# A change to a kernel

A Trainium2 kernel in Tile for eight cores. Each change is traced through the code before it is run; then its result is given, and at the end why.

## The inputs

From the reference program:

~~~python
D_MODEL = 1024
BATCH = 1
SEQ = 1024
DEPTH = 2
DEC_BATCH = 1
DEC_SEQ = 1024
PAST_LEN = 128
N_GROUPS = 4
GROUP_W = D_MODEL // N_GROUPS
HEAD_DIM = 64
CONV_A_W = 3
MLA_HEADS = GROUP_W // HEAD_DIM
MLA_NOPE = 64
MLA_ROPE = 32
MLA_V = GROUP_W // MLA_HEADS
MLA_Q_RANK = 3 * D_MODEL // 16
MLA_KV_RANK = D_MODEL // 8
ROPE_THETA = 10000.0
CONV_C_W = 31
SWA_HEADS = GROUP_W // HEAD_DIM
SWA_KV_HEADS = 2
SWA_G = SWA_HEADS // SWA_KV_HEADS
WINDOW = 128
BLOCK = 128
N_BUCKETS = 32
MAX_DIST = 128
EPS = 1e-6
NEG = -1e30
IN_SIZES = (
    GROUP_W, GROUP_W, GROUP_W, GROUP_W,
    MLA_Q_RANK, MLA_KV_RANK, MLA_ROPE, GROUP_W,
    GROUP_W, GROUP_W, GROUP_W,
    SWA_HEADS * HEAD_DIM, SWA_KV_HEADS * HEAD_DIM,
    SWA_KV_HEADS * HEAD_DIM, GROUP_W,
)
IN_WIDTH = sum(IN_SIZES)
kernel_name = "hybrid_parallel_group_encoder"
_drawn_inputs = setup_float32
def setup_float32(seed: int = 0) -> dict:
    key = jax.random.key(0)
    ks = jax.random.split(key, 20)
    f = jnp.float32
    nrm = lambda k, shape, sc: jax.random.normal(k, shape, f) * sc
    return {
        "x_prompt": jax.random.normal(ks[0], (BATCH, SEQ, D_MODEL), f),
        "x_sample": jax.random.normal(ks[1], (DEC_BATCH, DEC_SEQ, D_MODEL), f),
        "g_pre": 1.0 + nrm(ks[2], (DEPTH, D_MODEL), 0.01),
        "g_post": 1.0 + nrm(ks[3], (DEPTH, D_MODEL), 0.01),
        "w_in": nrm(ks[4], (DEPTH, D_MODEL, IN_WIDTH), D_MODEL ** -0.5),
        "w_out": nrm(ks[5], (DEPTH, N_GROUPS * GROUP_W, D_MODEL), (N_GROUPS * GROUP_W) ** -0.5),
        "conv_a_w": nrm(ks[6], (DEPTH, CONV_A_W, GROUP_W), CONV_A_W ** -0.5),
        "conv_a_b": nrm(ks[7], (DEPTH, GROUP_W), 0.01),
        "mla_g_q": 1.0 + nrm(ks[8], (DEPTH, MLA_Q_RANK), 0.01),
        "mla_w_q_up": nrm(ks[9], (DEPTH, MLA_Q_RANK, MLA_HEADS * (MLA_NOPE + MLA_ROPE)), MLA_Q_RANK ** -0.5),
        "mla_g_kv": 1.0 + nrm(ks[10], (DEPTH, MLA_KV_RANK), 0.01),
        "mla_w_kv_up": nrm(ks[11], (DEPTH, MLA_KV_RANK, MLA_HEADS * (MLA_NOPE + MLA_V)), MLA_KV_RANK ** -0.5),
        "conf_w_dw": nrm(ks[12], (DEPTH, CONV_C_W, GROUP_W), CONV_C_W ** -0.5),
        "conf_b_dw": nrm(ks[13], (DEPTH, GROUP_W), 0.01),
        "conf_ln_g": 1.0 + nrm(ks[14], (DEPTH, GROUP_W), 0.01),
        "conf_ln_b": nrm(ks[15], (DEPTH, GROUP_W), 0.01),
        "conf_w_pw": nrm(ks[16], (DEPTH, GROUP_W, GROUP_W), GROUP_W ** -0.5),
        "swa_sink": nrm(ks[17], (DEPTH, SWA_HEADS), 0.5),
        "rel_bias": nrm(ks[18], (N_BUCKETS, SWA_HEADS), 0.5),
    }
def setup_float32(seed=0):
    import zlib
    import numpy as np
    out = dict(_drawn_inputs(seed))
    spreads = {}
    factors = {'g_post': 5.161,
     'conv_a_b': 5.527,
     'mla_g_q': 8.0,
     'mla_g_kv': 8.0,
     'conf_b_dw': 4.748,
     'conf_ln_g': 7.963,
     'conf_ln_b': 8.0,
     'swa_sink': 64.0}
    for name, (base, spread) in spreads.items():
        noise = np.random.default_rng([zlib.crc32(name.encode()), seed]).standard_normal(out[name].shape)
        drawn = base * np.exp(spread * noise) if base else spread * noise
        out[name] = __import__('jax').numpy.asarray(drawn.astype(out[name].dtype))
    for name, factor in factors.items():
        out[name] = (out[name] * factor).astype(out[name].dtype)
    return out
def setup_inputs():
    return {k: jnp.asarray(v).astype(jnp.bfloat16) for k, v in setup_float32(0).items()}
~~~

## The kernel

This version passes the check below. Parts that the changes do not touch are left out, as marked.

~~~python
import math
import numpy as np
import ml_dtypes
import concourse.bass as bass
from concourse import mybir
dt = mybir.dt
F32, F32R, F16, BF16 = dt.float32, dt.float32r, dt.float16, dt.bfloat16
AF = mybir.ActivationFunctionType
OP = mybir.AluOpType
AX = mybir.AxisListType
GROUPS = [list(range(8))]
D = 1024
NK = 8
EPS = 1e-6
NEG = -1e30
QS = 96.0 ** -0.5
AB, AC, AH, AG = 0, 256, 512, 768
BQ, BG = 1024, 1376
CVA, CVB, CG = 1632, 1888, 2144
DQ, DK, DV, DG = 2400, 2656, 2784, 2912
R_DW, R_DWB, R_LNG, R_LNB, R_CAW, R_CAB = 0, 62, 64, 66, 68, 74
WARM = 60
M_LO, M_KT, M_V, M_UE, M_AE, M_SZ = 256, 512, 768, 1024, 1084, 1088
def input_shard_spec():
    rows = ("core_b", "hbm")
    return {"x_prompt": (None, rows, None), "x_sample": (None, rows, None)}
def _t5_buckets(rel):
    half, max_exact = 16, 8
    n = np.abs(rel)
    large = max_exact + (np.log(np.maximum(n, 1) / max_exact) / math.log(128 / max_exact) * (half - max_exact)).astype(np.int32)
    large = np.minimum(large, half - 1)
    return (rel > 0).astype(np.int32) * half + np.where(n < max_exact, n, large).astype(np.int32)
def _tables():
# ... lines 34 to 38 left out
    for b in range(4):
# ... lines 40 to 42 left out
        qt[b, :, 0] = np.tile(c2, (4, 1)) * QS
        qt[b, :, 1] = np.tile(s2, (4, 1)) * QS
# ... lines 45 to 50 left out
        left, right = c % 4 != 0, c % 4 != 3
# ... lines 52 to 61 left out
def kernel(tc, ins, outs):
    nc = tc.nc
    V, S, G, T, SP = nc.vector, nc.scalar, nc.gpsimd, nc.tensor, nc.sync
    NOSYNC = mybir.DependencyInfo(mybir.DependencyClass.NoSync, mybir.DependencyReason.DATA)
    first = {}
    def mm(out, lhsT, rhs, bank, start=False, stop=False):
        key = id(bank)
        is_first = key not in first
        i = T.matmul(out, lhsT, rhs, start=is_first, stop=stop, skip_group_check=True)
        if is_first:
            first[key] = (i, bank)
        else:
            tc.add_manual_dep(i.ins, first[key][0].ins.name, NOSYNC, reason="bank start")
        return i
# ... lines 76 to 82 left out
    btab = nc.dram_tensor("btab", [4, 512], BF16)
    spid = SP.partition_id()
    vpid = V.partition_id()
    base = (vpid // 4) * 4
    left = (vpid + 7) % 8
    right = (vpid + 1) % 8
    with tc.sbuf_pool(name="c", bufs=1) as cp, tc.sbuf_pool(name="w", bufs=1) as wp, \
            tc.sbuf_pool(name="r", bufs=2) as rp, tc.psum_pool(name="ps", bufs=3) as pp:
        def bank(tag="p"):
            return pp.tile([128, 512], F32, name="b" + tag, tag=tag, bufs={"p": 3, "s": 3, "o": 2}[tag])
        wcols = {}
        def load_w(l, name, lo, n, eng):
            if n == 256:
                t = wp.tile([128, NK, n], BF16, name="wcol", tag="wcol", bufs=6)
            else:
                t = wp.tile([128, NK, n], BF16, name="w_" + name)
            eng.dma_start(t[:], ins["w_in"][l, :, lo:lo + n].rearrange("(k p) n -> p k n", p=128))
            wcols[name] = t
        GROUPS_W = [("B", BQ, 352), ("Dkv", DK, 256), ("Cvb", CVB, 256), ("Cva", CVA, 256), ("Ah", AH, 256), ("Ac", AC, 256),
                    ("Dq", DQ, 256), ("Ag", AG, 256), ("Ab", AB, 256), ("Dg", DG, 256), ("Cg", CG, 256), ("Bg", BG, 256)]
        xr = cp.tile([128, 2, D], F32, name="xr")
        xb = rp.tile([128, 2, D], BF16, name="xb", tag="hL", bufs=1)
        idf = cp.tile([128, 128], F32, name="idf")
        stA = cp.tile([12, 256], BF16, name="stA")
        stB = rp.tile([76, 256], BF16, name="stB", tag="cv", bufs=1)
        V.memset(stA[:], 0.0)
        for t in range(2):
            SP.dma_start(xb[:, t], ins["x_prompt"][0, t * 128:(t + 1) * 128], cond=1 - spid // 4)
            SP.dma_start(xb[:, t], ins["x_sample"][0, t * 128:(t + 1) * 128], cond=spid // 4)
        S.dma_start(idf[:], id_d[:, :])
        S.dma_start(stA[0:8], ins["g_pre"][:, :].rearrange("l (r c) -> (l r) c", c=256))
        G.dma_start(stA[8:10, 0:192], ins["mla_g_q"][:, :])
        G.dma_start(stA[10:12, 0:128], ins["mla_g_kv"][:, :])
        load_w(0, "B", BQ, 352, SP)
        G.dma_start(stB[R_DW:R_DW + 62], ins["conf_w_dw"][:, :, :].rearrange("l k c -> (l k) c"))
        G.dma_start(stB[R_DWB:R_DWB + 2], ins["conf_b_dw"][:, :])
# ... lines 119 to 122 left out
        ktab = cp.tile([128, 2, 2, 32], F32, name="ktab")
        qtab = cp.tile([128, 2, 256], F32, name="qtab")
        msk = cp.tile([128, 4], F32, name="msk")
        b4 = spid % 4
        SP.dma_start(ktab[:], kt_d[bass.ds(b4, 1)].rearrange("o p t c d -> p (o t) c d"))
        load_w(0, *GROUPS_W[1], SP)
        SP.dma_start(msk[:], mask_d[bass.ds(spid, 1)].rearrange("o p c -> p (o c)"))
        SP.dma_start(qtab[:], qt_d[bass.ds(b4, 1)].rearrange("o p c q -> p (o c) q"))
        onesb = cp.tile([128, 128], BF16, name="onesb")
        V.memset(onesb[:], 1.0)
# ... lines 133 to 135 left out
        onesc = cp.tile([128, 128], BF16, name="onesc")
        V.memset(onesc[:], 1.0 / 256)
        mhalf = cp.tile([128, 8], F32, name="mhalf")
        V.memset(mhalf[:], -0.5)
        act0 = cp.tile([128, 1], F32, name="act0")
        S.activation(act0[:], mhalf[:, 0:1], AF.Tanh)
        ss = [rp.tile([128, 2], F32, name="ss") for t in range(2)]
        for t in range(2):
            junk = rp.tile([128, D], BF16, name="junk", tag="tm")
            S.activation(junk[:], xb[:, t], AF.Square, scale=1.0 / 32, accum_out=ss[t][:, 0:1])
            V.memset(ss[t][:, 1:2], 0.0)
            V.tensor_copy(xr[:, t], xb[:, t])
        idb = cp.tile([128, 128], BF16, name="idb")
        V.tensor_copy(idb[:], idf[:])
        PA = cp.tile([128, 2, 12], F32, name="PA")
        b = bank()
# ... lines 152 to 154 left out
        idr = cp.tile([128, 128], F32R, name="idr")
        id16 = cp.tile([128, 128], F16, name="id16")
        msg = cp.tile([128, M_SZ], F16, name="msg")
        kTx = cp.tile([128, 512], F16, name="kTx")
        vpd = cp.tile([128, 4, 2, 192], F16, name="vpd")
        qpad = cp.tile([128, 4, 256], F16, name="qpad")
        ux = cp.tile([128, 2, 286], F16, name="ux")
        wx = cp.tile([128, 2, 258], F32, name="wx")
        Kt = cp.tile([128, 4, 1024], F32R, name="Kt")
        Qt = cp.tile([128, 4, 256], F32R, name="Qt")
        Vt = cp.tile([128, 8, 4, 128], F16, name="Vt")
        mz = cp.tile([128, 2, 4, 32], F32R, name="mz")
        PT = cp.tile([128, 2, 76], F32, name="PT")
        PTh = cp.tile([128, 2, 76], F32, name="PTh")
        sinkb = cp.tile([128, 8], BF16, name="sinkb")
        rb = cp.tile([33, 4], BF16, name="rb")
        oh = rp.tile([33, 512], BF16, name="oh", tag="a1")
        bsb = rp.tile([4, 512], BF16, name="bsb", tag="a1")
        anti = rp.tile([128, 128], BF16, name="anti", tag="zh")
        bias = cp.tile([128, 2, 4, 384], BF16, name="bias")
        hank = rp.tile([128, 4, 384], BF16, name="hank", tag="Gk", bufs=1)
        sinks = cp.tile([128, 2, 2, 4], F32, name="sinks")
        def late_setup():
            b = bank()
            for c in range(2):
                mm(b[:, c * 76:(c + 1) * 76], stB[:, c * 128:(c + 1) * 128], idb[0:76, 0:76], b)
            V.tensor_copy(PT[:].rearrange("p c r -> p (c r)"), b[:, 0:152])
            V.tensor_scalar(PTh[:], PT[:], 0.5, None, OP.mult)
            V.tensor_copy(idr[:], idf[:])
            V.tensor_copy(id16[:], idf[:])
            b = bank()
            mm(b[0:4, :], rb[:], oh[:], b)
            V.tensor_copy(bsb[:], b[0:4, :])
            S.dma_start(btab[:, :], bsb[:])
            S.dma_start(hank[:], bass.AP(btab, 0, [[1, 128], [512, 4], [1, 384]]))
            for t in range(2):
                V.tensor_copy(sinks[:, :, t, :], sinkb[:].rearrange("p (l h) -> p l h", l=2))
        def bias_setup():
            for h in range(4):
                tb = bank()
                mm(tb[:, 0:384], anti[:], hank[:, h], tb)
                S.copy(bias[:, 0, h], tb[:, 0:384])
                G.tensor_copy(bias[:, 1, h], bias[:, 0, h])
            G.tensor_scalar(bias[:, 0, :, 0:128], bias[:, 0, :, 0:128], msk[:, 2:3], 0.0, OP.add, OP.add)
            G.tensor_scalar(bias[:, 1, :, 256:384], bias[:, 1, :, 256:384], msk[:, 3:4], 0.0, OP.add, OP.add)
        def pow_half(v, n, name):
            o = rp.tile([128, n], F32, name=name)
            i = G.tensor_tensor(o[:], v, mhalf[:, 0:n], OP.pow)
            return o, i
        hT = hL = None
        for l in range(2):
            for nme, lo, n in GROUPS_W[2 if l == 0 else 0:6]:
                load_w(l, nme, lo, n, SP)
            qu = wp.tile([128, 2, 384], BF16, name="qu")
# ... lines 209 to 211 left out
            kvu = wp.tile([128, 512], BF16, name="kvu")
            SP.dma_start(kvu[:], ins["mla_w_kv_up"][l])
            for nme, lo, n in GROUPS_W[6:]:
                load_w(l, nme, lo, n, SP)
            wpw = wp.tile([128, 2, 256], BF16, name="wpw")
            SP.dma_start(wpw[:], ins["conf_w_pw"][l].rearrange("(k p) n -> p k n", p=128))
            gpost = wp.tile([128, D], BF16, name="gpost")
            SP.dma_start(gpost[:], ins["g_post"][l:l + 1, :].broadcast_to([128, D]))
            wout = wp.tile([128, NK, D], BF16, name="wout")
            SP.dma_start(wout[:], ins["w_out"][l].rearrange("(k p) n -> p k n", p=128))
            W = dict(wcols)
            if l == 0:
                S.dma_start(rb[0:32], ins["rel_bias"][:, :])
                S.dma_start(oh[:], oh_d[:, :])
                S.dma_start(anti[:], anti_d[:, :])
                S.dma_start(sinkb[:], ins["swa_sink"][:, :].rearrange("l h -> (l h)").unsqueeze(0).broadcast_to([128, 8]))
                V.memset(rb[32:33], 1.0)
                G.memset(vpd[:], 0.0)
                G.memset(qpad[:], 0.0)
            hT = rp.tile([128, NK, 256], F16, name="hT", bufs=1)
            hL = rp.tile([128, NK, 256], F16, name="hL", tag="hL", bufs=1)
            for t in range(2):
                ts = slice(t * 128, (t + 1) * 128)
                v = rp.tile([128, 1], F32, name="vpre")
                V.tensor_scalar(v[:], ss[t][:, 0:1], ss[t][:, 1:2], EPS, OP.add, OP.add)
                rstd, _ = pow_half(v[:], 1, "rstd")
                d = rp.tile([128, 128], F32, name="dgx")
                V.tensor_scalar(d[:], idf[:], rstd[:], None, OP.mult)
                for kq in range(2):
                    b = bank()
                    for j in range(4):
                        k = kq * 4 + j
                        mm(b[:, j * 128:(j + 1) * 128], xr[:, t, k * 128:(k + 1) * 128], d[:], b)
                    for j in range(4):
                        k = kq * 4 + j
                        g = PA[:, k % 2, l * 4 + k // 2:l * 4 + k // 2 + 1]
                        S.activation(hT[:, k, ts], b[:, j * 128:(j + 1) * 128], AF.Copy, scale=g)
                        V.scalar_tensor_tensor(hL[:, k, ts], b[:, j * 128:(j + 1) * 128], g, hT[:, k, ts], OP.mult, OP.subtract)
            qA = rp.tile([128, 2, 256], F16, name="qA", bufs=1)
            qB = rp.tile([128, 256], F16, name="qB", bufs=1)
            krm = rp.tile([96, 256], F32, name="krm", bufs=1)
# ... lines 253 to 256 left out
            for t in range(2):
# ... lines 258 to 263 left out
                s2 = rp.tile([128, 2], F32, name="s2")
                jk = rp.tile([128, 192], F16, name="jk")
                S.activation(jk[:], b[:, 0:192], AF.Square, scale=192.0 ** -0.5, accum_out=s2[:, 0:1])
                S.activation(jk[:, 0:128], b[:, 192:320], AF.Square, scale=128.0 ** -0.5, accum_out=s2[:, 1:2])
                v2 = rp.tile([128, 2], F32, name="v2")
                V.tensor_scalar(v2[:], s2[:], EPS, None, OP.add)
                r2, _ = pow_half(v2[:], 2, "r2")
                nb = rp.tile([128, 352], F32, name="nb", tag="tm")
                ra = rp.tile([128, 32], F32, name="ra")
                rb2 = rp.tile([128, 32], F32, name="rb2")
# ... lines 274 to 280 left out
            def proj2(w, b):
                for c in range(2):
                    for k in range(NK):
                        mm(b[:, c * 256:(c + 1) * 256], w[:, k, c * 128:(c + 1) * 128], hT[:, k], b)
# ... lines 285 to 293 left out
            for t in range(2):
# ... lines 295 to 303 left out
                S.activation(qA[:, 0, ts], tb[:, 0:128], AF.Copy, scale=gqa)
                V.scalar_tensor_tensor(qA[:, 1, ts], tb[:, 0:128], gqa, qA[:, 0, ts], OP.mult, OP.subtract)
                S.activation(qB[0:64, ts], tb[0:64, 128:256], AF.Copy, scale=gqb)
                V.scalar_tensor_tensor(qB[64:128, ts], tb[0:64, 128:256], gqb, qB[0:64, ts], OP.mult, OP.subtract)
            b = bank()
            proj2(W["Cvb"], b)
            th = rp.tile([128, 512], F16, name="th", tag="th")
            S.activation(th[:], b[:], AF.Tanh, scale=0.5)
            b = bank()
            proj2(W["Cva"], b)
# ... lines 314 to 319 left out
            ahs = rp.tile([128, 512], F32, name="ahs", tag="tm")
# ... lines 321 to 324 left out
            aev = msg[:, M_AE:M_AE + 4].rearrange("p (c e) -> p c e", c=2)
            V.tensor_copy(aev[:, :, 0:1], wx[:, :, 1:2])
            V.tensor_copy(aev[:, :, 1:2], wx[:, :, 256:257])
            Gt = rp.tile([128, 8, M_SZ], F16, name="Gt", tag="gather", bufs=1)
            if l == 0:
                late_setup()
                bias_setup()
            Gk = rp.tile([96, 8, 256], F32, name="Gk", tag="Gk", bufs=1)
            with tc.collective(replica_groups=GROUPS, shared_outs=[Gt[:], Gk[64:96]], sems=1) as cc:
                (recv,) = cc.sems
                cc.remote_dma_broadcast_einops(Gk[64:96], krm[64:96], remote_sem=recv, repeat="R p f -> S p R f")
                cc.remote_dma_broadcast_einops(Gt[:], msg[:], remote_sem=recv, repeat="R p f -> S p R f")
                cc.wait_inc(recv, 32, acquire=[Gt[:], Gk[64:96]])
            gates = {}
            def gate(name):
                b = bank()
                proj2(W[name], b)
                th = rp.tile([128, 512], F16, name="th", tag="th")
                S.activation(th[:], b[:], AF.Tanh, scale=0.5)
                g = rp.tile([128, 512], F16, name="g_" + name, bufs=1)
                V.scalar_tensor_tensor(g[:], th[:], 1.0, b[:], OP.add, OP.mult)
                gates[name] = g
            def qproj(out, lhs, b):
                mm(out, lhs(0), qA[:, 0], b)
                mm(out, lhs(0), qA[:, 1], b)
                mm(out, lhs(1), qB[:], b)
            qsw = wp.tile([128, 2, 4, 32], BF16, name="qsw")
            qu4 = qu[:].rearrange("p k (h c) -> p k h c", h=4)
            qun = wp.tile([128, 2, 4, 64], BF16, name="qun")
            qur = wp.tile([128, 2, 4, 32], BF16, name="qur")
            kvn = wp.tile([128, 4, 64], BF16, name="kvn")
# ... lines 356 to 358 left out
            for kk in range(2):
                V.tensor_scalar(qsw[:, kk, :, 0:16], qu4[:, kk, :, 80:96], -1.0, None, OP.mult)
                V.tensor_copy(qsw[:, kk, :, 16:32], qu4[:, kk, :, 64:80])
            if l == 0:
                G.memset(Qt[96:128].bitcast(F32), 0.0)
                G.memset(Kt[96:128].bitcast(F32), 0.0)
                G.memset(Kt[96:97].bitcast(F32), 1.0)
                G.memset(mz[:].bitcast(F32), 0.0)
                G.memset(Vt[:], 1.0)
# ... lines 368 to 376 left out
            rq1 = rp.tile([128, 256], F32, name="rq1", tag="tm")
            rq2 = rp.tile([128, 256], F32, name="rq2", tag="tm")
# ... lines 379 to 392 left out
            abg = rp.tile([128, 512], F16, name="abg", bufs=1)
            V.tensor_tensor(abg[:], b[:], gates["Ag"][:], OP.mult)
            gate("Dg")
            gate("Cg")
            gate("Bg")
            V.tensor_copy(kTx[:, 0:128], Gt[:, bass.ds(left, 1), M_KT + 128:M_KT + 256].rearrange("p o c -> p (o c)"))
            V.tensor_copy(kTx[:, 384:512], Gt[:, bass.ds(right, 1), M_KT:M_KT + 128].rearrange("p o c -> p (o c)"))
            kvs = rp.tile([128, 4, 512], F16, name="kvs", tag="hL", bufs=1)
            V.tensor_copy(kvs[:], Gt[:, bass.ds(base, 4), 0:512])
            V.tensor_scalar(ux[:, :, 0:15], Gt[:, bass.ds(left, 1), M_UE:M_UE + 60].rearrange("p o (c e) -> p (o c) e", c=2)[:, :, 15:30], msk[:, 0:1], None, OP.mult)
            V.tensor_scalar(ux[:, :, 271:286], Gt[:, bass.ds(right, 1), M_UE:M_UE + 60].rearrange("p o (c e) -> p (o c) e", c=2)[:, :, 0:15], msk[:, 1:2], None, OP.mult)
            for h in range(4):
                (V if h % 2 else V).tensor_copy(Kt[64:96, h].rearrange("p (s q) -> p s q", s=4), Gk[64:96, bass.ds(base, 4), :])
            V.tensor_copy(vpd[:, 0, :, 64:128], Gt[:, bass.ds(left, 1), M_V + 128:M_V + 256].rearrange("p o (g c) -> p (o g) c", g=2))
            V.tensor_copy(vpd[:, 3, :, 64:128], Gt[:, bass.ds(right, 1), M_V:M_V + 128].rearrange("p o (g c) -> p (o g) c", g=2))
            V.tensor_scalar(wx[:, :, 0:1], Gt[:, bass.ds(left, 1), M_AE:M_AE + 4].rearrange("p o (c e) -> p (o c) e", c=2)[:, :, 1:2], msk[:, 0:1], None, OP.mult)
            V.tensor_scalar(wx[:, :, 257:258], Gt[:, bass.ds(right, 1), M_AE:M_AE + 4].rearrange("p o (c e) -> p (o c) e", c=2)[:, :, 0:1], msk[:, 1:2], None, OP.mult)
            m8 = rp.tile([128, 2, 4], F32, name="m8")
            n8 = rp.tile([128, 2, 4], F32, name="n8")
            s8 = rp.tile([128, 2, 4], F32, name="s8")
            e8 = rp.tile([128, 2, 4], F32, name="e8")
            r8 = rp.tile([128, 2, 4], F32, name="r8")
            Ps = {}
            def swa_scores(t):
                for h in range(4):
                    b = bank()
                    mm(b[:, 0:384], qpad[:, h, t * 128:(t + 1) * 128], kTx[:, t * 128:t * 128 + 384], b)
                    Sb = rp.tile([128, 384], F32, name="Sb", bufs=2)
                    V.tensor_tensor_reduce(Sb[:], b[:, 0:384], bias[:, t, h], 1.0, sinks[:, l, t, h:h + 1], OP.add, OP.max, m8[:, t, h:h + 1])
                    G.tensor_scalar(n8[:, t, h:h + 1], m8[:, t, h:h + 1], -1.0, 0.0, OP.mult, OP.add)
                    P = rp.tile([128, 384], F16, name="Pw", bufs=8)
                    S.activation(P[:], Sb[:], AF.Exp, bias=n8[:, t, h:h + 1], accum_out=s8[:, t, h:h + 1])
                    Ps[t, h] = P
                G.tensor_tensor(e8[:, t], sinks[:, l, t], n8[:, t], OP.add)
                S.activation(e8[:, t], e8[:, t], AF.Exp)
                G.tensor_tensor(r8[:, t], s8[:, t], e8[:, t], OP.add)
                V.reciprocal(r8[:, t], r8[:, t])
            kvu4 = kvu[:].rearrange("p (h c) -> p h c", h=4)
            swa_scores(0)
            for p in range(2):
                for half in range(2):
                    b = bank("s")
                    for s in range(2):
                        for part in range(2):
                            mm(b[:, s * 256:(s + 1) * 256], kvn[:, 2 * p:2 * p + 2].rearrange("p h c -> p (h c)"), kvs[:, half * 2 + s, part * 256:(part + 1) * 256], b)
                    hs = slice(half * 512, half * 512 + 512)
                    V.tensor_copy(Kt[0:64, 2 * p, hs], b[0:64])
                    S.copy(Kt[0:64, 2 * p + 1, hs], b[64:128])
            mp = rp.tile([128, 2, 2, 4], F32, name="mp")
            def maxima(h):
                for t in range(2):
                    for half in range(2):
                        b = bank("s")
                        mm(b[:], Qt[0:96, h, t * 128:(t + 1) * 128], Kt[0:96, h, half * 512:(half + 1) * 512], b)
                        V.tensor_reduce(mp[:, half, t, h:h + 1], b[:], AX.X, OP.max, negate=True)
            for h in range(4):
                maxima(h)
            swa_scores(1)
            V.tensor_tensor(mz[:, :, :, 0], mp[:, 0], mp[:, 1], OP.min)
# ... lines 452 to 456 left out
            for s in range(4):
# ... lines 458 to 461 left out
                Vv = Vt[:, 2 * s:2 * s + 2].rearrange("p i (g e) c -> p i g e c", e=2)
                S.copy(Vv[:, :, :, 0, 0:64], bv[:, :, :, 0])
                S.copy(Vv[:, :, :, 1, 64:128], bv[:, :, :, 1])
            dg = wp.tile([128, 2, 31, 128], BF16, name="dg", tag="dg")
            cv = rp.tile([128, 2, 256], F16, name="cv", tag="cv", bufs=1)
            cb = bank("o")
            for c in range(2):
                for k in range(31):
                    G.tensor_scalar(dg[:, c, k], idb[:], PTh[:, c, R_DW + l * 31 + k:R_DW + l * 31 + k + 1], 1.0, OP.mult, OP.mult)
                for k in range(31):
                    mm(cb[:, c * 256:(c + 1) * 256], dg[:, c, k], ux[:, c, k:k + 256], cb)
            for c in range(2):
                S.activation(cv[:, c], cb[:, c * 256:(c + 1) * 256], AF.Identity, bias=PT[:, c, R_DWB + l:R_DWB + l + 1])
            yd = rp.tile([128, 512], F16, name="yd", bufs=1)
            ydp = bank("o")
            for t in range(2):
                for h in range(4):
                    dr = rp.tile([128, 128], F16, name="dr", bufs=4)
# ... lines 480 to 483 left out
                    PTd = rp.tile([128, 384], F16, name="PTd", bufs=2)
                    if h % 2:
                        S.copy(PTd[:], b[:, 0:384])
                    else:
                        V.tensor_copy(PTd[:], b[:, 0:384])
                    g = h // 2
                    lo = 64 if h % 2 == 0 else 0
                    for k in range(3):
                        mm(ydp[:, g * 256 + t * 128:g * 256 + (t + 1) * 128], vpd[:, t + k, g, lo:lo + 128], PTd[:, k * 128:(k + 1) * 128], ydp)
# ... lines 493 to 496 left out
            xc = rp.tile([128, 2, 256], F16, name="xc", bufs=1)
            V.tensor_tensor(xc[:], cv[:], mb[:, 0:256].unsqueeze(1).broadcast_to([128, 2, 256]), OP.subtract)
            sq = rp.tile([128, 2, 256], F16, name="sq", tag="sq", bufs=1)
# ... lines 500 to 503 left out
            lv = rp.tile([128, 2], F32, name="lv")
# ... lines 505 to 507 left out
            for t in range(2):
                dl = rp.tile([128, 128], F16, name="dl")
# ... lines 510 to 512 left out
            zt = rp.tile([128, 2, 256], F16, name="zt", bufs=1)
            for c in range(2):
                gi, bi = R_LNG + l, R_LNB + l
                zh = rp.tile([128, 256], F16, name="zh", tag="zh")
                S.activation(zh[:], xc[:, c], AF.Tanh, scale=PTh[:, c, gi:gi + 1], bias=PTh[:, c, bi:bi + 1])
                za = rp.tile([128, 256], F16, name="za")
# ... lines 519 to 524 left out
            yc = rp.tile([128, 512], F16, name="yc", bufs=1)
            V.scalar_tensor_tensor(yc[:], b[:], 0.25, gates["Cg"][:], OP.mult, OP.mult)
            yb = rp.tile([128, 512], F16, name="yb", bufs=1)
            yn = rp.tile([128, 512], F16, name="yn", tag="sq", bufs=1)
            for p in range(2):
                O = bank("o")
                for e in range(2):
                    h = 2 * p + e
                    for kk in range(4):
# ... lines 534 to 537 left out
                        P = rp.tile([128, 512], F16, name="Pm", bufs=3)
                        S.activation(P[:], b[:], AF.Exp)
                        for i in range(2):
                            k = 2 * kk + i
                            mm(O[:, e * 256:(e + 1) * 256], Vt[:, k, h], P[:, i * 256:(i + 1) * 256], O)
                rc = rp.tile([128, 256], F32, name="rc", tag="a1")
                V.reciprocal(rc[0:64], O[64:128, 0:256])
                V.tensor_tensor(yn[0:64, p * 256:(p + 1) * 256], O[0:64, 0:256], rc[0:64], OP.mult)
                V.reciprocal(rc[64:128], O[0:64, 256:512])
                V.tensor_tensor(yn[64:128, p * 256:(p + 1) * 256], O[64:128, 256:512], rc[64:128], OP.mult)
                V.scalar_tensor_tensor(yb[:, p * 256:(p + 1) * 256], yn[:, p * 256:(p + 1) * 256], 0.5, gates["Bg"][:, p * 256:(p + 1) * 256], OP.mult, OP.mult)
            ya = rp.tile([128, 512], F16, name="ya", bufs=1)
            for c in range(2):
                a1 = rp.tile([128, 256], F32, name="a1", tag="a1")
                w3 = [PT[:, c, R_CAW + l * 3 + k:R_CAW + l * 3 + k + 1] for k in range(3)]
                V.tensor_scalar(a1[:], wx[:, c, 0:256], w3[0], PT[:, c, R_CAB + l:R_CAB + l + 1], OP.mult, OP.add)
                V.scalar_tensor_tensor(a1[:], wx[:, c, 1:257], w3[1], a1[:], OP.mult, OP.add)
                V.scalar_tensor_tensor(a1[:], wx[:, c, 2:258], w3[2], a1[:], OP.mult, OP.add)
                V.scalar_tensor_tensor(ya[:, c * 256:(c + 1) * 256], a1[:], 0.5, abg[:, c * 256:(c + 1) * 256], OP.mult, OP.mult)
            early = [(0, ya, 0), (1, ya, 1), (6, yd, 0), (7, yd, 1), (4, yc, 0), (5, yc, 1)]
            last = [(2, yb, 0), (3, yb, 1)]
            if l == 1:
                xo2 = rp.tile([128, 2, D], BF16, name="xo", tag="hL", bufs=1)
# ... lines 561 to 564 left out
            def wo(t, lst):
                for half in range(2):
                    b = bks[t, half]
                    for (k, y, c) in lst:
                        mm(b[:], y[:, c * 256 + t * 128:c * 256 + (t + 1) * 128], wout[:, k, half * 512:(half + 1) * 512], b)
            wo(0, early)
            wo(1, early)
            ss = []
            powi = None
            tms = {}
            for t in range(2):
                wo(t, last)
                sp = rp.tile([128, 2], F32, name="spost")
                for half in range(2):
                    hs = slice(half * 512, (half + 1) * 512)
                    b = bks[t, half]
                    jp = rp.tile([128, 512], F16, name="jp", tag="th")
                    S.activation(jp[:], b[:], AF.Square, scale=1.0 / 32, accum_out=sp[:, half:half + 1])
                    tm = rp.tile([128, 512], F32, name="tm", tag="tm", bufs=2)
                    V.tensor_tensor(tm[:], b[:], gpost[:, hs], OP.mult)
                    tms[half] = tm
                sv = rp.tile([128, 1], F32, name="sv")
                V.tensor_scalar(sv[:], sp[:, 0:1], sp[:, 1:2], EPS, OP.add, OP.add)
                ro, powi = pow_half(sv[:], 1, "ro")
                if l == 0:
                    sst = rp.tile([128, 2], F32, name="ss")
                    ss.append(sst)
                for half in range(2):
                    hs = slice(half * 512, (half + 1) * 512)
                    V.scalar_tensor_tensor(xr[:, t, hs] if l == 0 else xo2[:, t, hs], tms[half][:], ro[:], xr[:, t, hs], OP.mult, OP.add)
                    if l == 0:
                        jn = rp.tile([128, 512], F16, name="jn", tag="th")
                        S.activation(jn[:], xr[:, t, hs], AF.Square, scale=1.0 / 32, accum_out=sst[:, half:half + 1])
        for t in range(2):
            Go = (rp if t == 0 else wp).tile([128, 8, D], BF16, name="Go", tag="gather" if t == 0 else "dg", bufs=1)
            with tc.issue_after(powi.ins):
                with tc.collective(replica_groups=GROUPS, shared_outs=[Go[:]], sems=1) as cc:
                    (recv,) = cc.sems
# ... lines 603 to 608 left out
~~~

## The check

Each version is built for the chip and then run in the instruction-level simulator with its race detector on. The run must end, and the outputs must be finite and agree with the reference within bounds. A version can fail by a data race, a semaphore race, a deadlock, NaN or inf, wrong values, a read of memory that it has not written, or a refusal by the build. The simulator fills memory that was never written with NaN and refuses most reads of bytes that still belong to an earlier tile. Tile gives a tile its slot at its first write; tiles of one tag take their slots in the order in which the code first writes them, while other ready work may be reordered; a deadlock over slots is found when the kernel is built.

## Change 1, to the kernel above

~~~diff
--- before.py
+++ after.py
@@ -84,6 +84,7 @@
     spid = SP.partition_id()
     vpid = V.partition_id()
     base = (vpid // 4) * 4
+    sbase = (spid // 4) * 4
     left = (vpid + 7) % 8
     right = (vpid + 1) % 8
     with tc.sbuf_pool(name="c", bufs=1) as cp, tc.sbuf_pool(name="w", bufs=1) as wp, \
@@ -101,16 +102,22 @@
         GROUPS_W = [("B", BQ, 352), ("Dkv", DK, 256), ("Cvb", CVB, 256), ("Cva", CVA, 256), ("Ah", AH, 256), ("Ac", AC, 256),
                     ("Dq", DQ, 256), ("Ag", AG, 256), ("Ab", AB, 256), ("Dg", DG, 256), ("Cg", CG, 256), ("Bg", BG, 256)]
         xr = cp.tile([128, 2, D], F32, name="xr")
-        xb = rp.tile([128, 2, D], BF16, name="xb", tag="hL", bufs=1)
+        xP = rp.tile([128, 2, D], BF16, name="xP", tag="hL", bufs=1)
+        xS = rp.tile([128, 2, D], BF16, name="xS", tag="gather", bufs=1)
         idf = cp.tile([128, 128], F32, name="idf")
         stA = cp.tile([12, 256], BF16, name="stA")
         stB = rp.tile([76, 256], BF16, name="stB", tag="cv", bufs=1)
+        V.memset(xP[:], 0.0)
+        V.memset(xS[:], 0.0)
         V.memset(stA[:], 0.0)
+        sp_order = tc.manual_schedule(engines={mybir.EngineType.SP})
+        sp_order.__enter__()
         for t in range(2):
-            SP.dma_start(xb[:, t], ins["x_prompt"][0, t * 128:(t + 1) * 128], cond=1 - spid // 4)
-            SP.dma_start(xb[:, t], ins["x_sample"][0, t * 128:(t + 1) * 128], cond=spid // 4)
+            SP.dma_start(xP[:, t], ins["x_prompt"][0, t * 128:(t + 1) * 128], cond=1 - spid // 4)
+            SP.dma_start(xS[:, t], ins["x_sample"][0, t * 128:(t + 1) * 128], cond=spid // 4)
         S.dma_start(idf[:], id_d[:, :])
-        S.dma_start(stA[0:8], ins["g_pre"][:, :].rearrange("l (r c) -> (l r) c", c=256))
+        gpre = wp.tile([128, D], BF16, name="gpre")
+        S.dma_start(gpre[:], ins["g_pre"][0:1, :].broadcast_to([128, D]))
         G.dma_start(stA[8:10, 0:192], ins["mla_g_q"][:, :])
         G.dma_start(stA[10:12, 0:128], ins["mla_g_kv"][:, :])
         load_w(0, "B", BQ, 352, SP)
@@ -128,6 +135,7 @@
         load_w(0, *GROUPS_W[1], SP)
         SP.dma_start(msk[:], mask_d[bass.ds(spid, 1)].rearrange("o p c -> p (o c)"))
         SP.dma_start(qtab[:], qt_d[bass.ds(b4, 1)].rearrange("o p c q -> p (o c) q"))
+        sp_order.__exit__(None, None, None)
         onesb = cp.tile([128, 128], BF16, name="onesb")
         V.memset(onesb[:], 1.0)
         wb = bank("o")
@@ -140,11 +148,15 @@
         act0 = cp.tile([128, 1], F32, name="act0")
         S.activation(act0[:], mhalf[:, 0:1], AF.Tanh)
         ss = [rp.tile([128, 2], F32, name="ss") for t in range(2)]
+        xgs = []
         for t in range(2):
+            V.tensor_tensor(xr[:, t], xP[:, t], xS[:, t], OP.add)
             junk = rp.tile([128, D], BF16, name="junk", tag="tm")
-            S.activation(junk[:], xb[:, t], AF.Square, scale=1.0 / 32, accum_out=ss[t][:, 0:1])
+            S.activation(junk[:], xr[:, t], AF.Square, scale=1.0 / 32, accum_out=ss[t][:, 0:1])
             V.memset(ss[t][:, 1:2], 0.0)
-            V.tensor_copy(xr[:, t], xb[:, t])
+            xg = rp.tile([128, D], F32, name="xg", tag="xg", bufs=2)
+            V.tensor_tensor(xg[:], xr[:, t], gpre[:], OP.mult)
+            xgs.append(xg)
         idb = cp.tile([128, 128], BF16, name="idb")
         V.tensor_copy(idb[:], idf[:])
         PA = cp.tile([128, 2, 12], F32, name="PA")
@@ -165,6 +177,7 @@
         Vt = cp.tile([128, 8, 4, 128], F16, name="Vt")
         mz = cp.tile([128, 2, 4, 32], F32R, name="mz")
         PT = cp.tile([128, 2, 76], F32, name="PT")
+        PW = cp.tile([128, 2, 62], BF16, name="PW")
         PTh = cp.tile([128, 2, 76], F32, name="PTh")
         sinkb = cp.tile([128, 8], BF16, name="sinkb")
         rb = cp.tile([33, 4], BF16, name="rb")
@@ -172,7 +185,7 @@
         bsb = rp.tile([4, 512], BF16, name="bsb", tag="a1")
         anti = rp.tile([128, 128], BF16, name="anti", tag="zh")
         bias = cp.tile([128, 2, 4, 384], BF16, name="bias")
-        hank = rp.tile([128, 4, 384], BF16, name="hank", tag="Gk", bufs=1)
+        hank = wp.tile([128, 4, 384], BF16, name="hank", tag="dg")
         sinks = cp.tile([128, 2, 2, 4], F32, name="sinks")
         def late_setup():
             b = bank()
@@ -180,6 +193,7 @@
                 mm(b[:, c * 76:(c + 1) * 76], stB[:, c * 128:(c + 1) * 128], idb[0:76, 0:76], b)
             V.tensor_copy(PT[:].rearrange("p c r -> p (c r)"), b[:, 0:152])
             V.tensor_scalar(PTh[:], PT[:], 0.5, None, OP.mult)
+            V.tensor_copy(PW[:], PTh[:, :, 0:62])
             V.tensor_copy(idr[:], idf[:])
             V.tensor_copy(id16[:], idf[:])
             b = bank()
@@ -194,9 +208,9 @@
                 tb = bank()
                 mm(tb[:, 0:384], anti[:], hank[:, h], tb)
                 S.copy(bias[:, 0, h], tb[:, 0:384])
-                G.tensor_copy(bias[:, 1, h], bias[:, 0, h])
-            G.tensor_scalar(bias[:, 0, :, 0:128], bias[:, 0, :, 0:128], msk[:, 2:3], 0.0, OP.add, OP.add)
-            G.tensor_scalar(bias[:, 1, :, 256:384], bias[:, 1, :, 256:384], msk[:, 3:4], 0.0, OP.add, OP.add)
+                V.tensor_copy(bias[:, 1, h], bias[:, 0, h])
+            V.tensor_scalar(bias[:, 0, :, 0:128], bias[:, 0, :, 0:128], msk[:, 2:3], None, OP.add)
+            V.tensor_scalar(bias[:, 1, :, 256:384], bias[:, 1, :, 256:384], msk[:, 3:4], None, OP.add)
         def pow_half(v, n, name):
             o = rp.tile([128, n], F32, name=name)
             i = G.tensor_tensor(o[:], v, mhalf[:, 0:n], OP.pow)
@@ -213,6 +227,9 @@
             SP.dma_start(kvu[:], ins["mla_w_kv_up"][l])
             for nme, lo, n in GROUPS_W[6:]:
                 load_w(l, nme, lo, n, SP)
+            if l == 0:
+                gpre = wp.tile([128, D], BF16, name="gpre")
+                SP.dma_start(gpre[:], ins["g_pre"][1:2, :].broadcast_to([128, D]))
             wpw = wp.tile([128, 2, 256], BF16, name="wpw")
             SP.dma_start(wpw[:], ins["conf_w_pw"][l].rearrange("(k p) n -> p k n", p=128))
             gpost = wp.tile([128, D], BF16, name="gpost")
@@ -226,27 +243,34 @@
                 S.dma_start(anti[:], anti_d[:, :])
                 S.dma_start(sinkb[:], ins["swa_sink"][:, :].rearrange("l h -> (l h)").unsqueeze(0).broadcast_to([128, 8]))
                 V.memset(rb[32:33], 1.0)
-                G.memset(vpd[:], 0.0)
-                G.memset(qpad[:], 0.0)
             hT = rp.tile([128, NK, 256], F16, name="hT", bufs=1)
             hL = rp.tile([128, NK, 256], F16, name="hL", tag="hL", bufs=1)
             for t in range(2):
                 ts = slice(t * 128, (t + 1) * 128)
                 v = rp.tile([128, 1], F32, name="vpre")
                 V.tensor_scalar(v[:], ss[t][:, 0:1], ss[t][:, 1:2], EPS, OP.add, OP.add)
-                rstd, _ = pow_half(v[:], 1, "rstd")
+                rstd, rpow = pow_half(v[:], 1, "rstd")
                 d = rp.tile([128, 128], F32, name="dgx")
                 V.tensor_scalar(d[:], idf[:], rstd[:], None, OP.mult)
                 for kq in range(2):
                     b = bank()
                     for j in range(4):
                         k = kq * 4 + j
-                        mm(b[:, j * 128:(j + 1) * 128], xr[:, t, k * 128:(k + 1) * 128], d[:], b)
-                    for j in range(4):
-                        k = kq * 4 + j
-                        g = PA[:, k % 2, l * 4 + k // 2:l * 4 + k // 2 + 1]
-                        S.activation(hT[:, k, ts], b[:, j * 128:(j + 1) * 128], AF.Copy, scale=g)
-                        V.scalar_tensor_tensor(hL[:, k, ts], b[:, j * 128:(j + 1) * 128], g, hT[:, k, ts], OP.mult, OP.subtract)
+                        mm(b[:, j * 128:(j + 1) * 128], xgs[t][:, k * 128:(k + 1) * 128], d[:], b)
+                    bv = b[:].rearrange("p (j q) -> p j q", j=4)
+                    S.copy(hT[:, kq * 4:kq * 4 + 4, ts], bv)
+                    V.tensor_tensor(hL[:, kq * 4:kq * 4 + 4, ts], bv, hT[:, kq * 4:kq * 4 + 4, ts], OP.subtract)
+            if l == 0:
+                with tc.issue_after(rpow.ins):
+                    G.memset(vpd[:], 0.0)
+                    G.memset(qpad[:], 0.0)
+                    for h in range(4):
+                        G.memset(Qt[96:128, h].bitcast(F32), 0.0)
+                        G.memset(Kt[96:128, h].bitcast(F32), 0.0)
+                        G.memset(Kt[96:97, h].bitcast(F32), 1.0)
+                    G.memset(mz[:].bitcast(F32), 0.0)
+                    for k in range(8):
+                        G.memset(Vt[:, k], 1.0)
             qA = rp.tile([128, 2, 256], F16, name="qA", bufs=1)
             qB = rp.tile([128, 256], F16, name="qB", bufs=1)
             krm = rp.tile([96, 256], F32, name="krm", bufs=1)
@@ -305,6 +329,8 @@
                 V.scalar_tensor_tensor(qA[:, 1, ts], tb[:, 0:128], gqa, qA[:, 0, ts], OP.mult, OP.subtract)
                 S.activation(qB[0:64, ts], tb[0:64, 128:256], AF.Copy, scale=gqb)
                 V.scalar_tensor_tensor(qB[64:128, ts], tb[0:64, 128:256], gqb, qB[0:64, ts], OP.mult, OP.subtract)
+            if l == 0:
+                late_setup()
             b = bank()
             proj2(W["Cvb"], b)
             th = rp.tile([128, 512], F16, name="th", tag="th")
@@ -326,9 +352,6 @@
             V.tensor_copy(aev[:, :, 0:1], wx[:, :, 1:2])
             V.tensor_copy(aev[:, :, 1:2], wx[:, :, 256:257])
             Gt = rp.tile([128, 8, M_SZ], F16, name="Gt", tag="gather", bufs=1)
-            if l == 0:
-                late_setup()
-                bias_setup()
             Gk = rp.tile([96, 8, 256], F32, name="Gk", tag="Gk", bufs=1)
             with tc.collective(replica_groups=GROUPS, shared_outs=[Gt[:], Gk[64:96]], sems=1) as cc:
                 (recv,) = cc.sems
@@ -359,12 +382,6 @@
             for kk in range(2):
                 V.tensor_scalar(qsw[:, kk, :, 0:16], qu4[:, kk, :, 80:96], -1.0, None, OP.mult)
                 V.tensor_copy(qsw[:, kk, :, 16:32], qu4[:, kk, :, 64:80])
-            if l == 0:
-                G.memset(Qt[96:128].bitcast(F32), 0.0)
-                G.memset(Kt[96:128].bitcast(F32), 0.0)
-                G.memset(Kt[96:97].bitcast(F32), 1.0)
-                G.memset(mz[:].bitcast(F32), 0.0)
-                G.memset(Vt[:], 1.0)
             b = bank()
             for p in range(2):
                 qproj(b[:, p * 256:(p + 1) * 256], lambda kk: qun[:, kk, 2 * p:2 * p + 2].rearrange("p h c -> p (h c)"), b)
@@ -391,10 +408,15 @@
             b = bank()
             proj2(W["Ab"], b)
             abg = rp.tile([128, 512], F16, name="abg", bufs=1)
-            V.tensor_tensor(abg[:], b[:], gates["Ag"][:], OP.mult)
+            V.scalar_tensor_tensor(abg[:], b[:], 0.5, gates["Ag"][:], OP.mult, OP.mult)
             gate("Dg")
+            if l == 0:
+                bias_setup()
             gate("Cg")
             gate("Bg")
+            dg = wp.tile([128, 2, 31, 128], BF16, name="dg", tag="dg")
+            for c in range(2):
+                V.tensor_tensor(dg[:, c], idb[:].unsqueeze(1).broadcast_to([128, 31, 128]), PW[:, c, l * 31:l * 31 + 31].unsqueeze(2).broadcast_to([128, 31, 128]), OP.mult)
             V.tensor_copy(kTx[:, 0:128], Gt[:, bass.ds(left, 1), M_KT + 128:M_KT + 256].rearrange("p o c -> p (o c)"))
             V.tensor_copy(kTx[:, 384:512], Gt[:, bass.ds(right, 1), M_KT:M_KT + 128].rearrange("p o c -> p (o c)"))
             kvs = rp.tile([128, 4, 512], F16, name="kvs", tag="hL", bufs=1)
@@ -402,11 +424,21 @@
             V.tensor_scalar(ux[:, :, 0:15], Gt[:, bass.ds(left, 1), M_UE:M_UE + 60].rearrange("p o (c e) -> p (o c) e", c=2)[:, :, 15:30], msk[:, 0:1], None, OP.mult)
             V.tensor_scalar(ux[:, :, 271:286], Gt[:, bass.ds(right, 1), M_UE:M_UE + 60].rearrange("p o (c e) -> p (o c) e", c=2)[:, :, 0:15], msk[:, 1:2], None, OP.mult)
             for h in range(4):
-                (V if h % 2 else V).tensor_copy(Kt[64:96, h].rearrange("p (s q) -> p s q", s=4), Gk[64:96, bass.ds(base, 4), :])
+                SP.dma_start(Kt[64:96, h].bitcast(F32).rearrange("p (s q) -> p s q", s=4), Gk[64:96, bass.ds(sbase, 4), :])
             V.tensor_copy(vpd[:, 0, :, 64:128], Gt[:, bass.ds(left, 1), M_V + 128:M_V + 256].rearrange("p o (g c) -> p (o g) c", g=2))
             V.tensor_copy(vpd[:, 3, :, 64:128], Gt[:, bass.ds(right, 1), M_V:M_V + 128].rearrange("p o (g c) -> p (o g) c", g=2))
             V.tensor_scalar(wx[:, :, 0:1], Gt[:, bass.ds(left, 1), M_AE:M_AE + 4].rearrange("p o (c e) -> p (o c) e", c=2)[:, :, 1:2], msk[:, 0:1], None, OP.mult)
             V.tensor_scalar(wx[:, :, 257:258], Gt[:, bass.ds(right, 1), M_AE:M_AE + 4].rearrange("p o (c e) -> p (o c) e", c=2)[:, :, 0:1], msk[:, 1:2], None, OP.mult)
+            ya = rp.tile([128, 512], F16, name="ya", bufs=1)
+            for c in range(2):
+                a1 = rp.tile([128, 256], F32, name="a1", tag="a1p", bufs=1)
+                a2 = rp.tile([128, 256], F32, name="a2", tag="a2p", bufs=1)
+                w3 = [PT[:, c, R_CAW + l * 3 + k:R_CAW + l * 3 + k + 1] for k in range(3)]
+                G.tensor_scalar(a1[:], wx[:, c, 0:256], w3[0], PT[:, c, R_CAB + l:R_CAB + l + 1], OP.mult, OP.add)
+                for k in (1, 2):
+                    G.tensor_scalar(a2[:], wx[:, c, k:k + 256], w3[k], 1.0, OP.mult, OP.mult)
+                    G.tensor_tensor(a1[:], a1[:], a2[:], OP.add)
+                G.tensor_tensor(ya[:, c * 256:(c + 1) * 256], a1[:], abg[:, c * 256:(c + 1) * 256], OP.mult)
             m8 = rp.tile([128, 2, 4], F32, name="m8")
             n8 = rp.tile([128, 2, 4], F32, name="n8")
             s8 = rp.tile([128, 2, 4], F32, name="s8")
@@ -436,7 +468,7 @@
                         for part in range(2):
                             mm(b[:, s * 256:(s + 1) * 256], kvn[:, 2 * p:2 * p + 2].rearrange("p h c -> p (h c)"), kvs[:, half * 2 + s, part * 256:(part + 1) * 256], b)
                     hs = slice(half * 512, half * 512 + 512)
-                    V.tensor_copy(Kt[0:64, 2 * p, hs], b[0:64])
+                    S.copy(Kt[0:64, 2 * p, hs], b[0:64])
                     S.copy(Kt[0:64, 2 * p + 1, hs], b[64:128])
             mp = rp.tile([128, 2, 2, 4], F32, name="mp")
             def maxima(h):
@@ -445,9 +477,11 @@
                         b = bank("s")
                         mm(b[:], Qt[0:96, h, t * 128:(t + 1) * 128], Kt[0:96, h, half * 512:(half + 1) * 512], b)
                         V.tensor_reduce(mp[:, half, t, h:h + 1], b[:], AX.X, OP.max, negate=True)
-            for h in range(4):
+            for h in range(2):
                 maxima(h)
             swa_scores(1)
+            for h in range(2, 4):
+                maxima(h)
             V.tensor_tensor(mz[:, :, :, 0], mp[:, 0], mp[:, 1], OP.min)
             b = bank("s")
             for t in range(2):
@@ -462,12 +496,9 @@
                 Vv = Vt[:, 2 * s:2 * s + 2].rearrange("p i (g e) c -> p i g e c", e=2)
                 S.copy(Vv[:, :, :, 0, 0:64], bv[:, :, :, 0])
                 S.copy(Vv[:, :, :, 1, 64:128], bv[:, :, :, 1])
-            dg = wp.tile([128, 2, 31, 128], BF16, name="dg", tag="dg")
             cv = rp.tile([128, 2, 256], F16, name="cv", tag="cv", bufs=1)
             cb = bank("o")
             for c in range(2):
-                for k in range(31):
-                    G.tensor_scalar(dg[:, c, k], idb[:], PTh[:, c, R_DW + l * 31 + k:R_DW + l * 31 + k + 1], 1.0, OP.mult, OP.mult)
                 for k in range(31):
                     mm(cb[:, c * 256:(c + 1) * 256], dg[:, c, k], ux[:, c, k:k + 256], cb)
             for c in range(2):
@@ -482,10 +513,7 @@
                     for k in range(3):
                         mm(b[:, k * 128:(k + 1) * 128], Ps[t, h][:, k * 128:(k + 1) * 128], dr[:], b)
                     PTd = rp.tile([128, 384], F16, name="PTd", bufs=2)
-                    if h % 2:
-                        S.copy(PTd[:], b[:, 0:384])
-                    else:
-                        V.tensor_copy(PTd[:], b[:, 0:384])
+                    S.copy(PTd[:], b[:, 0:384])
                     g = h // 2
                     lo = 64 if h % 2 == 0 else 0
                     for k in range(3):
@@ -525,7 +553,6 @@
             yc = rp.tile([128, 512], F16, name="yc", bufs=1)
             V.scalar_tensor_tensor(yc[:], b[:], 0.25, gates["Cg"][:], OP.mult, OP.mult)
             yb = rp.tile([128, 512], F16, name="yb", bufs=1)
-            yn = rp.tile([128, 512], F16, name="yn", tag="sq", bufs=1)
             for p in range(2):
                 O = bank("o")
                 for e in range(2):
@@ -541,19 +568,13 @@
                             k = 2 * kk + i
                             mm(O[:, e * 256:(e + 1) * 256], Vt[:, k, h], P[:, i * 256:(i + 1) * 256], O)
                 rc = rp.tile([128, 256], F32, name="rc", tag="a1")
-                V.reciprocal(rc[0:64], O[64:128, 0:256])
-                V.tensor_tensor(yn[0:64, p * 256:(p + 1) * 256], O[0:64, 0:256], rc[0:64], OP.mult)
-                V.reciprocal(rc[64:128], O[0:64, 256:512])
-                V.tensor_tensor(yn[64:128, p * 256:(p + 1) * 256], O[64:128, 256:512], rc[64:128], OP.mult)
-                V.scalar_tensor_tensor(yb[:, p * 256:(p + 1) * 256], yn[:, p * 256:(p + 1) * 256], 0.5, gates["Bg"][:, p * 256:(p + 1) * 256], OP.mult, OP.mult)
-            ya = rp.tile([128, 512], F16, name="ya", bufs=1)
-            for c in range(2):
-                a1 = rp.tile([128, 256], F32, name="a1", tag="a1")
-                w3 = [PT[:, c, R_CAW + l * 3 + k:R_CAW + l * 3 + k + 1] for k in range(3)]
-                V.tensor_scalar(a1[:], wx[:, c, 0:256], w3[0], PT[:, c, R_CAB + l:R_CAB + l + 1], OP.mult, OP.add)
-                V.scalar_tensor_tensor(a1[:], wx[:, c, 1:257], w3[1], a1[:], OP.mult, OP.add)
-                V.scalar_tensor_tensor(a1[:], wx[:, c, 2:258], w3[2], a1[:], OP.mult, OP.add)
-                V.scalar_tensor_tensor(ya[:, c * 256:(c + 1) * 256], a1[:], 0.5, abg[:, c * 256:(c + 1) * 256], OP.mult, OP.mult)
+                sm = rp.tile([128, 256], F32, name="sm", tag="sm", bufs=1)
+                S.copy(sm[0:64], O[64:128, 0:256])
+                S.copy(sm[64:128], O[0:64, 256:512])
+                V.reciprocal(rc[:], sm[:])
+                V.scalar_tensor_tensor(rc[:], rc[:], 0.5, gates["Bg"][:, p * 256:(p + 1) * 256], OP.mult, OP.mult)
+                V.tensor_tensor(yb[0:64, p * 256:(p + 1) * 256], O[0:64, 0:256], rc[0:64], OP.mult)
+                V.tensor_tensor(yb[64:128, p * 256:(p + 1) * 256], O[64:128, 256:512], rc[64:128], OP.mult)
             early = [(0, ya, 0), (1, ya, 1), (6, yd, 0), (7, yd, 1), (4, yc, 0), (5, yc, 1)]
             last = [(2, yb, 0), (3, yb, 1)]
             if l == 1:
@@ -570,6 +591,7 @@
             wo(0, early)
             wo(1, early)
             ss = []
+            xgn = []
             powi = None
             tms = {}
             for t in range(2):
@@ -594,7 +616,12 @@
                     V.scalar_tensor_tensor(xr[:, t, hs] if l == 0 else xo2[:, t, hs], tms[half][:], ro[:], xr[:, t, hs], OP.mult, OP.add)
                     if l == 0:
                         jn = rp.tile([128, 512], F16, name="jn", tag="th")
+                        if half == 0:
+                            xg = rp.tile([128, D], F32, name="xg", tag="xg", bufs=2)
+                            xgn.append(xg)
+                        V.tensor_tensor(xg[:, hs], xr[:, t, hs], gpre[:, hs], OP.mult)
                         S.activation(jn[:], xr[:, t, hs], AF.Square, scale=1.0 / 32, accum_out=sst[:, half:half + 1])
+            xgs = xgn
         for t in range(2):
             Go = (rp if t == 0 else wp).tile([128, 8, D], BF16, name="Go", tag="gather" if t == 0 else "dg", bufs=1)
             with tc.issue_after(powi.ins):
~~~

### Trace

1. Hunks in order.
- `sbase` on SP.
- `xb` becomes `xP` (tag `hL`) and `xS` (tag `gather`), with memsets, an SP manual order and `gpre` [128,1024] BF16 in `wp`.
- `xg` F32, tag `xg`, bufs 2.
- `PW`; `hank` moves to `wp` tag `dg`; the bias fix-ups go to V.
- A second `gpre` load for row 1.
- The hT/hL build reads `xgs`; the memsets sit behind `rpow`.
- `late_setup` and `bias_setup` move.
- `abg` takes the 0.5; `dg` is built by V from `PW`.
- Kt rows 64:96 come by SP DMA; `ya` is built on G with tags `a1p`, `a2p`.
- Copies move to S; maxima are split around `swa_scores(1)`; `sm` replaces `yn`; `xgn` is made at the end of layer 0.

2. Input load. Core 0 has `spid // 4` = 0: xP is loaded and xS stays at its memset 0. Core 5 is the reverse. `V.tensor_tensor(xr[:, t], xP[:, t], xS[:, t], OP.add)` therefore gives the value exactly, and no skipped DMA leaves NaN. xP is released before hL's first write, and xS before Gt's, because their only readers are these adds.

3. Does removing g_pre from stA leave PA unwritten? `V.memset(stA[:], 0.0)` covers all 12 rows and the G DMAs fill rows 8 to 11. The g columns 0 to 7 are zero, and the printed hT loop no longer reads them.

4. Normalisation. Column k*128+p of `xg` is x times g_pre at that column, and `d` is diag(rstd), so bank column j holds g·x·rstd transposed. The old scalar `PA[:, k % 2, l*4 + k//2]` is the same g element. For kq=1, j=3, k is 7 and the slice is 896:1024. `bv` is [128,4,128], equal to `hT[:, 4:8, ts]`. V takes one PSUM and one SBUF input, which is legal.

5. Is g_pre row 1 in place in time, and row 0 intact while read? Row 0 is read by the two `xg` products before the loop. The second `gpre` write waits for those reads. In layer 0's tail `xg[:, hs]` reads the rebound tile, and `xgs = xgn` feeds layer 1. Tag `xg` holds two tiles; the third waits for layer 0's first matmuls, long issued. No cycle arises.

6. vpd, qpad, Qt, Kt, mz and Vt are memset after the hT loop and before all later uses in code order. Each `Kt[96:97, h]` write of 1.0 follows its `Kt[96:128, h]` zero. Both are on G, and Tile supplies the wait. Each edge goes from a G memset to the earlier G `rpow`, so it points backward only.

7. Setup move. `late_setup` reads stB, idb, rb and oh, all loaded earlier in code. `hank` is written there and read by `bias_setup` after `gate("Dg")`. `dg`, the same slot, is written later still. `anti` holds a `zh` slot until then, and the first `zh` comes much later. `bias` is complete before `swa_scores(0)`.

8. `dg`. Entry [c,k] is idb times PW[:, c, l*31+k], and PW is PTh columns 0:62. For l=1, k=30 the column is 61, the last. Halving a BF16 value is exact in BF16 here, so the taps equal the old ones. Both operands are broadcast in free dimensions only. Layer 1's build waits for layer 0's conv matmuls.

9. Kt DMA. Source `Gk[64:96, bass.ds(sbase, 4), :]` is 32×4×256 F32; the destination is 32×4×256 viewed as F32, so there is no cast on SP. Offsets are 0 or 4, within 8 slots. The source tile is acquired by `wait_inc(recv, 32, ...)`, and each DMA has a Tile completion semaphore. Partitions 64:96 are disjoint from the rows S writes and G clears. The SP queue waits on the collective here, but the layer's weight loads precede it in code, and the gates that free wcol slots do not wait on this DMA.

10. `ya`. G reads wx after V wrote columns 0 and 257. For c=1, k=2 the slice is 2:258, the end. All operands are SBUF. The 0.5 moved into `abg`, so the product agrees. `ya` stays live until `wo`; it has one slot and layer 1 writes it after layer 0's reads.

11. MLA tail. The sums sit in O[64:128, 0:256] for e=0 and O[0:64, 256:512] for e=1. The two `S.copy` calls put them in sm[0:64] and sm[64:128], and together they write all of sm before the reciprocal. `rc` then holds 0.5·gate/sum, and `gates["Bg"]` has the same layout as yb. Values are as before. The maxima split writes all four h columns before `mz` uses them.

12. Space remains. Growth per partition is xg 2×4096 = 8192, gpre 2048, PW 256, and a1p, a2p and sm 3072, in all 13568 bytes. `hank` leaves Gk, whose slot stays 8192 for Gk itself; `yn` leaves `sq`, which stays 1024; xP, xS and hank fit inside existing slots. Nothing is given back.

13. Pool `c`, old, in bytes: xr 8192, idf/stA/ktab 1536, qtab 2048, ones and small constants 608, idb/PA 352, idr/id16 768, msg 2176, kTx 1024, vpd 3072, qpad 2048, ux/wx 3232, Kt 16384, Qt 4096, Vt 8192, mz 1024, PT/PTh 1216, bias 6144, rest 128. Sum 62240.

14. Pool `w`, old: wcol 6×4096 = 24576, w_B 5632, qu 1536, kvu 1024, wpw 1024, gpost 2048, wout 16384, qsw/qun/qur/kvn 2560, and tag `dg` at Go's size 16384. Sum 71168.

15. Pool `r`, old:
- hT 4096, hL 4096, gather 17408, Gk 8192, cv 1024, tm 4096, a1 2048, zh 1024: 41984.
- dgx 1024, qA/qB/krm 2560, jk 768, ra/rb2 512, th 2048, four gates 4096, abg 1024: 12032, reaching 54016.
- Sb 3072, Pw 6144, dr 1024, PTd 1536: reaching 65792.
- yd/xc/sq/zt 4096, dl 512, za 1024, yc/yb/ya 3072, Pm 3072: reaching 77568.
- About sixteen small names at two 32-byte slots each: about 78592.

16. Old printed total: 62240 + 71168 + 78592 = 212000. The Trainium skill (SBUF — State Buffer) gives 224 KiB active less a 16 KiB descriptor scratch, about 208 KiB, or 212992 bytes. The old kernel fits with about 1 KiB left, consistent with its passing if the omitted lines hold almost no tiles. The new total is 212000 + 13568 = 225568, about 12.3 KiB over 212992. All three pools are open at once in one `with`, so no region is reused between them. Rounding of small tiles cannot absorb 12 KiB. The figure does lie below the raw 229376, so the finding rests on the scratch being reserved; G does issue DMAs here.

17. Weighing. Dataflow, indices, operands and orders all closed; the riskiest new access is the SP read of Gk, closed by `cc.wait_inc(recv, 32, acquire=[Gt[:], Gk[64:96]])`. The space sum does not close, and it would be met first, at build. The forecast is a refusal for lack of SBUF, with doubt left by the omitted lines and the exact usable limit.

Verdict before the run: the build refuses it (chance of passing: 42 in 100).

### Result

The version was refused by the build.

~~~text
ValueError: Not enough space for pool "r" with 87.875 kb per partition, max_allocated=0 in MemoryType.SB. There was 75.3125 kb per partition left
Pool allocated at kernel.py:109
~~~

## Trying a fix

Steps 12 and 16 found this fault. Pool "r" asks for 87.875 kb with 75.3125 kb left, so 12864 bytes are missing. The added xg, gpre, a1p, a2p and sm take 13312; only homing all of them in existing slots that are free then covers it.

~~~diff
--- before.py
+++ after.py
@@ -117,5 +117,5 @@
             SP.dma_start(xS[:, t], ins["x_sample"][0, t * 128:(t + 1) * 128], cond=spid // 4)
         S.dma_start(idf[:], id_d[:, :])
-        gpre = wp.tile([128, D], BF16, name="gpre")
+        gpre = wp.tile([128, D], BF16, name="gpre", tag="dg")
         S.dma_start(gpre[:], ins["g_pre"][0:1, :].broadcast_to([128, D]))
         G.dma_start(stA[8:10, 0:192], ins["mla_g_q"][:, :])
@@ -149,5 +149,5 @@
         S.activation(act0[:], mhalf[:, 0:1], AF.Tanh)
         ss = [rp.tile([128, 2], F32, name="ss") for t in range(2)]
-        xgs = []
+        xgs = rp.tile([128, 2, D], F32, name="xg", tag="Gk", bufs=1)
         for t in range(2):
             V.tensor_tensor(xr[:, t], xP[:, t], xS[:, t], OP.add)
@@ -155,7 +155,5 @@
             S.activation(junk[:], xr[:, t], AF.Square, scale=1.0 / 32, accum_out=ss[t][:, 0:1])
             V.memset(ss[t][:, 1:2], 0.0)
-            xg = rp.tile([128, D], F32, name="xg", tag="xg", bufs=2)
-            V.tensor_tensor(xg[:], xr[:, t], gpre[:], OP.mult)
-            xgs.append(xg)
+            V.tensor_tensor(xgs[:, t], xr[:, t], gpre[:], OP.mult)
         idb = cp.tile([128, 128], BF16, name="idb")
         V.tensor_copy(idb[:], idf[:])
@@ -228,7 +226,4 @@
             for nme, lo, n in GROUPS_W[6:]:
                 load_w(l, nme, lo, n, SP)
-            if l == 0:
-                gpre = wp.tile([128, D], BF16, name="gpre")
-                SP.dma_start(gpre[:], ins["g_pre"][1:2, :].broadcast_to([128, D]))
             wpw = wp.tile([128, 2, 256], BF16, name="wpw")
             SP.dma_start(wpw[:], ins["conf_w_pw"][l].rearrange("(k p) n -> p k n", p=128))
@@ -257,5 +252,5 @@
                     for j in range(4):
                         k = kq * 4 + j
-                        mm(b[:, j * 128:(j + 1) * 128], xgs[t][:, k * 128:(k + 1) * 128], d[:], b)
+                        mm(b[:, j * 128:(j + 1) * 128], xgs[:, t, k * 128:(k + 1) * 128], d[:], b)
                     bv = b[:].rearrange("p (j q) -> p j q", j=4)
                     S.copy(hT[:, kq * 4:kq * 4 + 4, ts], bv)
@@ -432,6 +427,6 @@
             ya = rp.tile([128, 512], F16, name="ya", bufs=1)
             for c in range(2):
-                a1 = rp.tile([128, 256], F32, name="a1", tag="a1p", bufs=1)
-                a2 = rp.tile([128, 256], F32, name="a2", tag="a2p", bufs=1)
+                a1 = rp.tile([128, 256], F32, name="a1", tag="a1")
+                a2 = rp.tile([128, 256], F32, name="a2", tag="a1")
                 w3 = [PT[:, c, R_CAW + l * 3 + k:R_CAW + l * 3 + k + 1] for k in range(3)]
                 G.tensor_scalar(a1[:], wx[:, c, 0:256], w3[0], PT[:, c, R_CAB + l:R_CAB + l + 1], OP.mult, OP.add)
@@ -569,5 +564,5 @@
                             mm(O[:, e * 256:(e + 1) * 256], Vt[:, k, h], P[:, i * 256:(i + 1) * 256], O)
                 rc = rp.tile([128, 256], F32, name="rc", tag="a1")
-                sm = rp.tile([128, 256], F32, name="sm", tag="sm", bufs=1)
+                sm = rp.tile([128, 256], F32, name="sm", tag="a1")
                 S.copy(sm[0:64], O[64:128, 0:256])
                 S.copy(sm[64:128], O[0:64, 256:512])
@@ -592,5 +587,8 @@
             wo(1, early)
             ss = []
-            xgn = []
+            if l == 0:
+                gpre = wp.tile([128, D], BF16, name="gpre", tag="dg")
+                SP.dma_start(gpre[:], ins["g_pre"][1:2, :].broadcast_to([128, D]))
+                xgn = rp.tile([128, 2, D], F32, name="xg", tag="Gk", bufs=1)
             powi = None
             tms = {}
@@ -617,8 +615,5 @@
                     if l == 0:
                         jn = rp.tile([128, 512], F16, name="jn", tag="th")
-                        if half == 0:
-                            xg = rp.tile([128, D], F32, name="xg", tag="xg", bufs=2)
-                            xgn.append(xg)
-                        V.tensor_tensor(xg[:, hs], xr[:, t, hs], gpre[:, hs], OP.mult)
+                        V.tensor_tensor(xgn[:, t, hs], xr[:, t, hs], gpre[:, hs], OP.mult)
                         S.activation(jn[:], xr[:, t, hs], AF.Square, scale=1.0 / 32, accum_out=sst[:, half:half + 1])
             xgs = xgn
~~~

Pool "r" drops 8192 + 3072 to 78720 bytes, and gpre's 2048 raises the space left to 79168, so 448 stay free. The slots alternate xg, Gk, xg, Gk and gpre, hank, dg, gpre, dg, Go, each use ending before the next begins in code. Tag a1 holds at most two live tiles at printed places. The remaining risk is another fault hidden by the refusal, or a left-out user of these tags. Chance of passing: 80 in 100.

The patched version passed the check.

The pass confirms that every pool now fits and that the shared slots raise no deadlock or race; it was not run on a chip. The patch cures the fault for the check. It gives up the early load of `gpre` row 1, which waits for layer 0's readers of `dg`, and the separate slots of `a1`, `a2` and `sm`. "only homing all of them" is too strong: by the sizes, one slot fewer than `bufs=6` on tag `wcol` would yield 4096 bytes.

## Why change 1 failed

All three pools are open in one `with`, so none reuses another's space, and "r" must fit in what "c" and "w" leave. A tag costs its largest tile times its slots, so a tile that leaves a tag frees nothing while one as large stays. Before the change, about 704 bytes of spare space protected these lines: the 13568 bytes added less the shortage.

On a chip. The build refuses this version, so no program exists and nothing reaches a chip.

The trace in hindsight. Steps 12 to 16 decided it, and they hold.

Recounted, step 15's "r" plus 8192 and 3072 gives 89856 bytes, against 89984 in the message. Steps 13 and 14 plus 256 and 2048 give 135712 for "c" and "w"; with the 77120 bytes left, that is 212832, within 160 of step 16's 212992. Its overrun of 12576 compares with the real 12864.

The refusal settles step 16's doubt between 212992 and the raw 229376: the scratch is reserved. Steps 15 and 16 rested on a guess for small tiles and on left-out lines holding almost none, which the figures bear out. The refused version never ran. The patched version's pass bears out the dataflow on the lines that it keeps, but not the slots of `xg` and `gpre` as step 5 traced them, since both moved.

To carry over. When a change adds tags or slots to a nearly full SBUF, add up every open pool in bytes against 208 KiB per partition, and credit a moved or dropped tile only if its old tag's largest tile shrinks, its slots become fewer or the tag disappears.
